# A change to a kernel

A Trainium2 kernel in Tile. Each change is traced through the code before it is run; then its result is given, and at the end why.

## The inputs

From the reference program:

~~~python
D_MODEL = 1024
BATCH = 1
SEQ = 256
DEPTH = 2
CHUNK = 64
MEM_LEN = 256
Q_BLOCK = 128
N_MIXERS = 2
DA_HEADS = 6
DA_HEAD_DIM = 64
DA_WIDTH = DA_HEADS * 2 * DA_HEAD_DIM
HG_HEADS = 6
HG_KEY_DIM = 128
HG_VAL_DIM = 128
HG_KEY_WIDTH = HG_HEADS * HG_KEY_DIM
HG_VAL_WIDTH = HG_HEADS * HG_VAL_DIM
MEM_HEADS = 4
MEM_HEAD_DIM = 64
MEM_WIDTH = MEM_HEADS * MEM_HEAD_DIM
MIX_WIDTH = DA_WIDTH + MEM_WIDTH
D_FF_DENSE = 2816
N_EXPERTS = 8
TOP_K = 2
D_FF_EXPERT = 3584
EPS = 1e-6
MASK_VALUE = -1e30
N_A = (DEPTH + 1) // 2
N_B = DEPTH // 2
kernel_name = "hybrid_diffattn_hgrn2_moe_trunk"
F32 = jnp.float32
_drawn_inputs = setup_inputs
def setup_inputs(seed: int = 0) -> dict:
    key = jax.random.key(seed)
    ks = iter(jax.random.split(key, 40))
    D = D_MODEL
    res = (2.0 * DEPTH) ** -0.5
    def nrm(shape, scale):
        return jax.random.normal(next(ks), shape, F32) * scale
    def gain(shape):
        return 1.0 + 0.02 * jax.random.normal(next(ks), shape, F32)
    return {
        "x": nrm((BATCH, SEQ, D), 1.0),
        "mem": nrm((BATCH, MEM_LEN, D), 1.0),
        "a_norm_mix": gain((N_A, D)),
        "a_w_in": nrm((N_A, D, 3 * DA_WIDTH + MEM_WIDTH), D ** -0.5),
        "a_lam_q1": nrm((N_A, DA_HEAD_DIM), 0.1),
        "a_lam_k1": nrm((N_A, DA_HEAD_DIM), 0.1),
        "a_lam_q2": nrm((N_A, DA_HEAD_DIM), 0.1),
        "a_lam_k2": nrm((N_A, DA_HEAD_DIM), 0.1),
        "a_subln": gain((N_A, 2 * DA_HEAD_DIM)),
        "a_mem_norm": gain((N_A, D)),
        "a_w_mem_kv": nrm((N_A, D, 2 * MEM_WIDTH), D ** -0.5),
        "a_w_out": nrm((N_A, MIX_WIDTH, D), MIX_WIDTH ** -0.5 * res),
        "b_norm_mix": gain((N_B, D)),
        "b_w_in": nrm((N_B, D, 2 * HG_KEY_WIDTH + 2 * HG_VAL_WIDTH + MEM_WIDTH), D ** -0.5),
        "b_lb_logits": nrm((N_B, HG_KEY_WIDTH), 0.5),
        "b_out_norm": gain((N_B, HG_VAL_DIM)),
        "b_mem_norm": gain((N_B, D)),
        "b_w_mem_kv": nrm((N_B, D, 2 * MEM_WIDTH), D ** -0.5),
        "b_w_out": nrm((N_B, HG_VAL_WIDTH + MEM_WIDTH, D), (HG_VAL_WIDTH + MEM_WIDTH) ** -0.5 * res),
        "dense_norm": gain((N_A, D)),
        "dense_w_gate_up": nrm((N_A, D, 2 * D_FF_DENSE), D ** -0.5),
        "dense_w_down": nrm((N_A, D_FF_DENSE, D), D_FF_DENSE ** -0.5 * res),
        "moe_norm": gain((N_B, D)),
        "moe_router": nrm((N_B, D, N_EXPERTS), D ** -0.5),
        "moe_w_gate_up": nrm((N_B, N_EXPERTS, D, 2 * D_FF_EXPERT), D ** -0.5),
        "moe_w_down": nrm((N_B, N_EXPERTS, D_FF_EXPERT, D), D_FF_EXPERT ** -0.5 * res),
        "final_norm": gain((D,)),
    }
def setup_inputs(seed=0):
    import zlib
    import numpy as np
    out = dict(_drawn_inputs(seed))
    spreads = {}
    factors = {'a_lam_k1': 3.43,
     'a_lam_q2': 3.707,
     'a_subln': 7.065,
     'a_mem_norm': 8.0,
     'b_norm_mix': 4.832,
     'b_out_norm': 24.296,
     'b_mem_norm': 27.337,
     'dense_norm': 4.795,
     'moe_norm': 11.164,
     'final_norm': 7.884}
    for name, (base, spread) in spreads.items():
        noise = np.random.default_rng([zlib.crc32(name.encode()), seed]).standard_normal(out[name].shape)
        drawn = base * np.exp(spread * noise) if base else spread * noise
        out[name] = __import__('jax').numpy.asarray(drawn.astype(out[name].dtype))
    for name, factor in factors.items():
        out[name] = (out[name] * factor).astype(out[name].dtype)
    return out
~~~

## The kernel

This version passes the check below. Parts that the changes do not touch are left out, as marked.

~~~python
import math
from contextlib import ExitStack
import numpy as np
import concourse.bass as bass
import concourse.tile as tile
from concourse import mybir
from concourse._compat import with_exitstack
F32 = mybir.dt.float32
F32R = mybir.dt.float32r
I32 = mybir.dt.int32
AF = mybir.ActivationFunctionType
ALU = mybir.AluOpType
AX = mybir.AxisListType
P = 128
D = 1024
S = 256
M = 256
KB = D // P
NH = 6
DW = 768
MH = 4
MD = 64
FFD = 2816
NE = 8
FFE = 3584
NJ = FFE // 512
CAP = 128
EPS = 1e-6
LAM0 = 0.8 - 0.6 * float(np.exp(-0.3 * 0))
SLOPES = [float(np.float32(2.0 ** (-8.0 * (i + 1) / NH))) for i in range(NH)]
BIG = 1e32
TINY = 2.0 ** -63
TW = 2048
C_ID, C_UP, C_ONE, C_IOTA, C_END = 0, 128, 256, 384, 512
T_DIST, T_END = 0, 384
R_SUB, R_ON, R_LAM, R_END = 0, 128, 256, 512
G_A, G_AM, G_D, G_B, G_BM, G_COLS = range(6)
RAW, RAW2, HL = 3, 6, 3
SB = 4
NT = 10 + 4 + 4 + 33 + 13 + 4
# ... lines 41 to 70 left out
def _kb(w, c0, n=256):
    return w[:, c0:c0 + n].reshape(KB, P, n).transpose(1, 0, 2)
def _stream(i):
    out = []
    def add(a):
        out.append(np.ascontiguousarray(a).reshape(P, TW))
# ... lines 77 to 102 left out
    def down(e, j):
        for h in range(2):
            add(dn[e, 512 * j:512 * j + 512, 512 * h:512 * h + 512].reshape(4, P, 512).transpose(1, 0, 2))
# ... lines 106 to 111 left out
class Weights:
    def __init__(self, nc, wts, pool, order, side=None):
        self.nc, self.wts, self.order, self.side = nc, wts, order, side
        self.pool, self.more = pool, None
        self.loads = self.splits = self.used = self.turn = 0
        self.raw, self.ready, self.late = [], [], []
    def load(self, parts=1):
        if self.loads >= len(self.order):
            return
        if self.more is None or self.turn % (RAW + RAW2) < RAW:
            raw = self.pool.tile([P, TW], F32, tag="raw", bufs=RAW, name="raw")
        else:
            raw = self.more.tile([P, TW], F32, tag="raw2", bufs=RAW2, name="raw2")
# ... lines 125 to 130 left out
    def issue(self):
        for dma in self.load() or ():
            dma()
    def split(self, parts=1):
# ... lines 135 to 139 left out
        hi = self.pool.tile([P, TW], F32R, tag="hi", bufs=HL, name="hi")
        lo = self.pool.tile([P, TW], F32R, tag="lo", bufs=HL, name="lo")
# ... lines 142 to 155 left out
    def catch_up(self):
        if self.late:
            self.late.pop(0)()
            self.issue()
    def next(self, held=0):
        while self.splits < min(self.used - held + HL, len(self.order)):
            self.split()
        while len(self.late) >= self.splits - self.used > 0:
            self.catch_up()
        self.used += 1
        return self.ready.pop(0)
class Side:
    def __init__(self):
        self.todo, self.n, self.at, self.base = [], 0, 0, 0
    def phase(self):
        self.base = self.at
    def add(self, pos, fn, *args):
        self.after(self.base + pos - self.at, fn, *args)
    def after(self, d, fn, *args):
        self.todo.append((self.at + d, self.n, fn, args))
        self.n += 1
    def tick(self):
        self.at += 1
        self.run(self.at)
    def run(self, upto=1 << 30):
        while self.todo:
            self.todo.sort(key=lambda x: x[:2])
            if self.todo[0][0] > upto:
                return
            _, _, fn, args = self.todo.pop(0)
            fn(*args)
@with_exitstack
def trunk(ctx, tc, xT_in, memT_in, wts, gcols, grows, rows, lbl, router, cst_in, tab_in, u_in, msk_in, out):
    nc = tc.nc
    V, A, T, G = nc.vector, nc.scalar, nc.tensor, nc.gpsimd
    def pool(name, side):
        return tc.tile_pool(name=name, bufs=1, side=side, reuse_waits="tile")
# ... lines 193 to 195 left out
    ps = ctx.enter_context(tc.tile_pool(name="ps", bufs=1, space=bass.MemoryType.PSUM))
    ctx.enter_context(tc.manual_schedule())
    def pa():
        return ps.tile([P, 512], F32, tag="a", bufs=3, name="pa")
    def pb():
        return ps.tile([P, 512], F32, tag="b", bufs=2, name="pb")
    def pc():
        return ps.tile([P, 512], F32, tag="c", bufs=3, name="pc")
    side = Side()
    W = Weights(nc, wts, wp, list(range(NT + NE * NJ * 6)), side)
# ... lines 206 to 212 left out
    W.order[NT:] = moe_order
    def mm3(o, sh, sl, mh, ml, first, last):
        T.matmul(o, lhsT=sh, rhs=mh, start=first, stop=False)
        T.matmul(o, lhsT=sh, rhs=ml, start=False, stop=False)
        T.matmul(o, lhsT=sl, rhs=mh, start=False, stop=last)
    def split(hi, lo, src):
        A.activation(hi, src, AF.Copy)
        V.tensor_tensor(out=lo, in0=src, in1=hi.bitcast(F32), op=ALU.subtract)
    def v2(o):
        return o.rearrange("p (a b) -> p a b", a=2)
    def rstd_of(ss, n, width):
        m = main.tile([P, 4], F32, name="meansq", bufs=4)
        r = main.tile([P, 4], F32, name="rstd", bufs=8)
        V.tensor_scalar(m[:, :width], ss, 1.0 / n, EPS, op0=ALU.mult, op1=ALU.add)
        G.tensor_tensor(out=r[:, :width], in0=m[:, :width], in1=nhalf[:, :width], op=ALU.pow)
        return r
    def scaled_blocks(hi, lo, xT, gi, ks):
        for k in ks:
            gk = gc[:, gi * KB + k:gi * KB + k + 1]
            A.activation(hi[:, k], xT[:, k], AF.Copy, scale=gk)
            V.scalar_tensor_tensor(lo[:, k], xT[:, k], gk, hi[:, k].bitcast(F32), op0=ALU.mult, op1=ALU.subtract)
    class Norm:
        def __init__(self):
            self.sq = {}
        def square(self, xT, ks):
            n = ks[0] // 2
            self.sq[n] = main.tile([P, 2, S], F32, name="sq", bufs=3)
            A.activation(self.sq[n], xT[:, ks[0]:ks[0] + 2], AF.Square)
        def sum(self, ks):
            n = ks[0] // 2
            if n:
                V.tensor_tensor(out=self.sq[n], in0=self.sq[n], in1=self.sq[n - 1], op=ALU.add)
        def reduce(self):
            self.o = pc()
            for h in range(2):
                for i in range(2):
                    T.matmul(self.o[:, i:i + 1], lhsT=self.sq[KB // 2 - 1][:, h, i * P:(i + 1) * P], rhs=one,
                             start=h == 0 and i == 0, stop=h == 1 and i == 1)
        def rsqrt(self):
            self.r = rstd_of(self.o[:, 0:2], D, 2)
        def diag(self):
            self.dg = main.tile([P, 2, P], F32, name="dg")
            for i in range(2):
                V.tensor_scalar(self.dg[:, i], ident, self.r[:, i:i + 1], None, op0=ALU.mult)
        def spread(self):
            o = pc()
            T.matmul(o[:, :S], lhsT=cst[:, C_ONE:C_ONE + P], rhs=self.dg.rearrange("p a b -> p (a b)"), start=True, stop=True)
            self.row = main.tile([P, S], F32, name="row", bufs=2)
            A.activation(self.row, o[:, :S], AF.Copy)
        def blocks(self, at, xT, ks):
            side.after(at, self.square, xT, ks)
            side.after(at + 2, self.sum, ks)
        def plan(self, at):
            for d, fn in ((0, self.reduce), (2, self.rsqrt), (5, self.diag), (7, self.spread)):
                side.after(at + d, fn)
    def hilo():
        return (main.tile([P, KB, S], F32R, tag="hh", name="hh"), main.tile([P, KB, S], F32R, tag="hl", name="hl"))
    ALLK = tuple(range(KB))
    def group(o, act, w, tok, b, ks, first, last):
        hh, hl = act
        wh, wl = w
        for n, k in enumerate(ks):
            if tok:
                c = slice(b * P, b * P + P)
                mm3(o[:, b], hh[:, k, c], hl[:, k, c], wh[:, k], wl[:, k], first and n == 0, last and n == len(ks) - 1)
            else:
                c = slice(b * P, b * P + P)
                mm3(o[:, b], wh[:, k, c], wl[:, k, c], hh[:, k], hl[:, k], first and n == 0, last and n == len(ks) - 1)
            if n % 2:
                side.tick()
    def taken(held=0):
        return tuple(t.rearrange("p (k n) -> p k n", k=KB) for t in W.next(held))
    def product(act, tok):
        w = taken()
        o = v2(pa())
        for b in range(2):
            group(o, act, w, tok, b, ALLK, True, True)
        return o
    def products_late(act, tok, early, n):
        ws = [taken(m) for m in range(n)]
        os = [v2(pa()) for _ in range(n)]
        late = [k for k in ALLK if k not in early]
        for o, w in zip(os, ws):
            for b in range(2):
                group(o, act, w, tok, b, early, b == 0, False)
        for o, w in zip(os, ws):
            for b in range(2):
                group(o, act, w, tok, b, late, False, b == 1)
        return os
    def times_row(dst, o, row):
        V.tensor_tensor(out=dst, in0=o, in1=row.unsqueeze(1).to_broadcast([P, 2, S]), op=ALU.mult)
    def times_col(dst, o, r):
        for i in range(2):
            A.activation(dst[:, i], o[:, i], AF.Copy, scale=r[:, i:i + 1])
    def transposed(hi, lo, m, k2):
        o = pc()
        for k in range(2):
            for i in range(2):
                c = (2 * k2 + k) * P
                T.transpose(out=o[:, k * S + i * P:k * S + i * P + P], in_=m[:, i, c:c + P], identity=ident)
        split(hi[:, 2 * k2:2 * k2 + 2].rearrange("p a b -> p (a b)"),
              lo[:, 2 * k2:2 * k2 + 2].rearrange("p a b -> p (a b)"), o)
    class Softmax:
        def maxima(self, pl, s, srcs, scale):
            self.pl, self.s, self.srcs, self.scale = pl, s, srcs, scale
            self.mx = pl.tile([P, 4], F32, name="mx", bufs=3)
            n = 0
            for src in srcs:
                V.tensor_reduce(out=self.mx[:, n:n + src.shape[1]], in_=src, axis=AX.X, op=ALU.max)
                n += src.shape[1]
            V.tensor_scalar(self.mx, self.mx, -scale, None, op0=ALU.mult)
        def exps(self):
            self.r = self.pl.tile([P, 4], F32, name="sm", bufs=4)
            n = 0
            for src in self.srcs:
                for m in range(src.shape[1]):
                    A.activation(self.s[:, n], src[:, m], AF.Exp, bias=self.mx[:, n:n + 1], scale=self.scale,
                                 accum_out=self.r[:, n:n + 1])
                    n += 1
        def invert(self):
            V.reciprocal(out=self.r, in_=self.r)
    class MemAttention(Softmax):
        def __init__(self, pl, nb, banks, i, mixed):
            self.pl, self.nb, self.banks, self.i, self.mixed, self.pT, self.om = pl, nb, banks, i, mixed, {}, {}
        def scores(self, qm, km):
            i = self.i
            self.o = [self.banks(), self.banks()]
            for h2 in range(2):
                for hh in range(2):
                    rs = slice(hh * MD, hh * MD + MD)
                    T.matmul(self.o[hh][:, h2 * M:(h2 + 1) * M], lhsT=qm[rs, h2, i * P:(i + 1) * P], rhs=km[rs, h2],
                             start=True, stop=True)
        def maximum(self):
            s = self.pl.tile([P, MH, M], F32, tag="s", bufs=self.nb, name="sm_s")
            self.maxima(self.pl, s, [v2(self.o[0]), v2(self.o[1])], MD ** -0.5)
        def turn(self, hh):
            pt = pc()
            for h2 in range(2):
                for m in range(2):
                    n = h2 * 2 + m
                    T.transpose(out=pt[:, n * P:(n + 1) * P], in_=self.s[:, hh * 2 + h2, m * P:(m + 1) * P], identity=ident)
            self.pT[hh] = self.pl.tile([P, 4, P], F32, name="pT", bufs=2)
            A.activation(self.pT[hh].rearrange("p a b -> p (a b)"), pt, AF.Copy)
        def values(self, hh, vm):
            om = pc()
            for h2 in range(2):
                h = h2 * 2 + hh
                for m in range(2):
                    T.matmul(om[:, h2 * MD:(h2 + 1) * MD], lhsT=self.pT[hh][:, h2 * 2 + m], rhs=vm[:, m, h * MD:(h + 1) * MD],
                             start=m == 0, stop=m == 1)
            self.om[hh] = om
        def scaled(self, hh):
            V.tensor_tensor(out=self.mixed[:, self.i, DW:].rearrange("p (h2 hh d) -> p h2 hh d", h2=2, hh=2)[:, :, hh],
                            in0=self.om[hh][:, :P].rearrange("p (h d) -> p h d", h=2),
                            in1=self.r[:, 2 * hh:2 * hh + 2].unsqueeze(2).to_broadcast([P, 2, MD]), op=ALU.mult)
        def plan(self, at, qm, km, vm):
            side.add(at, self.scores, qm, km)
            side.add(at + 2, self.maximum)
            side.add(at + 5, self.exps)
            side.add(at + 9, self.invert)
            for hh in range(2):
                side.add(at + 9 + 2 * hh, self.turn, hh)
                side.add(at + 12 + 2 * hh, self.values, hh, vm)
                side.add(at + 13 + 2 * hh, self.scaled, hh)
    gc = keep.tile([P, G_COLS * KB], F32, name="gc")
    xT = main.tile([P, KB, S], F32, tag="xT", name="xT")
    cst = keep.tile([P, C_END], F32, name="cst")
    rw = main.tile([P, R_END], F32, name="rw")
    ident = cst[:, C_ID:C_ID + P]
    nhalf = keep.tile([P, 4], F32, name="nhalf")
    V.memset(nhalf, -0.5)
    one = keep.tile([P, 1], F32, name="one")
    V.memset(one, 1.0)
    memT = keep.tile([P, KB, S], F32, tag="x", name="memT")
    nc.sync.dma_start(gc, gcols)
    with pool("ta", "right") as ta:
        tab = ta.tile([P, T_END], F32, name="tab")
# ... lines 390 to 398 left out
        lg = main.tile([P, NH], F32, name="lg")
        nc.sync.dma_start(lg, lbl)
        wr = keep.tile([P, KB, NE], F32, name="wr")
# ... lines 402 to 406 left out
        nx, nm = Norm(), Norm()
# ... lines 408 to 411 left out
        lam = ta.tile([P, 4], F32, name="lam")
        lb = main.tile([P, 3, NH], F32, name="lb")
        sub = ta.tile([P, P], F32, name="sub")
        qT = ta.tile([P, 6, S], F32, name="qT")
        kT = ta.tile([P, 6, S], F32, name="kT")
        vt = ta.tile([P, 2, DW], F32, name="vt")
        qm = ta.tile([P, 2, S], F32, name="qm")
        mixed = main.tile([P, 2, D], F32, tag="mixed", name="mixed")
        def scalars():
            ljunk = ta.tile([P, 64], F32, name="ljunk")
            for n in range(2):
                a = rw[:, R_LAM + n * 128:R_LAM + n * 128 + 64]
                b = rw[:, R_LAM + n * 128 + 64:R_LAM + n * 128 + 128]
                V.scalar_tensor_tensor(ljunk, a, 1.0, b, op0=ALU.mult, op1=ALU.mult, accum_out=lam[:, n:n + 1])
            A.activation(lam[:, 0:2], lam[:, 0:2], AF.Exp)
            V.scalar_tensor_tensor(lam[:, 2:3], lam[:, 1:2], -LAM0, lam[:, 0:1], op0=ALU.add, op1=ALU.subtract)
            V.tensor_scalar(sub, rw[:, R_SUB:R_SUB + P], 1.0 - LAM0, None, op0=ALU.mult)
        def lower():
            V.tensor_tensor(out=lb[:, 0], in0=lg, in1=lg, op=ALU.subtract)
            A.activation(lb[:, 0], lb[:, 0], AF.Exp)
            V.reciprocal(out=lb[:, 1], in_=lb[:, 0])
            V.tensor_tensor(out=lb[:, 0], in0=lb[:, 0], in1=lb[:, 1], op=ALU.mult)
            V.tensor_tensor(out=lb[:, 1], in0=lb[:, 0], in1=lb[:, 0], op=ALU.subtract)
            V.tensor_scalar(lb[:, 2], lb[:, 1], -1.0, 1.0, op0=ALU.mult, op1=ALU.add)
        class DiffAttention(Softmax):
            def __init__(self, t, i):
                self.t, self.i, self.nk = t, i, P * (i + 1)
            def scores(self):
                t, i, nk = self.t, self.i, self.nk
                self.o = [pb(), pb()]
                for h in range(2):
                    c = slice(h * nk, h * nk + nk)
                    for m in range(2):
                        rs = slice(m * 64, m * 64 + 64)
                        T.matmul(self.o[m][:, c], lhsT=qT[rs, 2 * t + h, i * P:(i + 1) * P], rhs=kT[rs, 2 * t + h, :nk],
                                 start=True, stop=True)
            def biased(self):
                t, i, nk = self.t, self.i, self.nk
                tb = tab[:, 0:128] if i == 0 else tab[:, 128:384]
                s = ta.tile([P, 4, S], F32, tag="s", bufs=SB, name="s")[:, :, :nk]
                for h in range(2):
                    for m in range(2):
                        V.scalar_tensor_tensor(s[:, 2 * h + m], tb, -8.0 * SLOPES[2 * t + h],
                                               self.o[m][:, h * nk:h * nk + nk], op0=ALU.mult, op1=ALU.add)
                self.maxima(ta, s, [s], 0.125)
            def combine(self):
                s, r = self.s, self.r
                self.invert()
                rl = ta.tile([P, 4], F32, name="rl", bufs=2)
                V.tensor_scalar(rl, r, lam[:, 2:3], None, op0=ALU.mult)
                for h in range(2):
                    V.tensor_scalar(s[:, 2 * h + 1], s[:, 2 * h + 1], rl[:, 2 * h + 1:2 * h + 2], None, op0=ALU.mult)
                    V.scalar_tensor_tensor(s[:, 2 * h], s[:, 2 * h], r[:, 2 * h:2 * h + 1], s[:, 2 * h + 1],
                                           op0=ALU.mult, op1=ALU.add)
            def turn(self):
                i, nk = self.i, self.nk
                pt = pc()
                for h in range(2):
                    for k in range(i + 1):
                        n = h * (i + 1) + k
                        T.transpose(out=pt[:, n * P:(n + 1) * P], in_=self.s[:, 2 * h, k * P:(k + 1) * P], identity=ident)
                self.aT = ta.tile([P, 2 * i + 2, P], F32, name=f"aT{i}", bufs=3)
                A.activation(self.aT, pt[:, :2 * nk].rearrange("p (a b) -> p a b", a=2 * i + 2), AF.Copy)
            def values(self):
                t, i = self.t, self.i
                self.o = pc()
                for h in range(2):
                    c = (2 * t + h) * P
                    for k in range(i + 1):
                        T.matmul(self.o[:, h * P:(h + 1) * P], lhsT=self.aT[:, h * (i + 1) + k], rhs=vt[:, k, c:c + P],
                                 start=k == 0, stop=k == i)
                self.ss = ta.tile([P, 2], F32, name="ss2", bufs=3)
                junk = ta.tile([P, P], F32, name="junk")
                for h in range(2):
                    A.activation(junk, self.o[:, h * P:(h + 1) * P], AF.Square, accum_out=self.ss[:, h:h + 1])
            def rms(self):
                self.r2 = rstd_of(self.ss, P, 2)
            def norm(self):
                t, i = self.t, self.i
                for h in range(2):
                    V.scalar_tensor_tensor(mixed[:, i, (2 * t + h) * P:(2 * t + h + 1) * P], self.o[:, h * P:(h + 1) * P],
                                           self.r2[:, h:h + 1], sub, op0=ALU.mult, op1=ALU.mult)
            def plan(self, p, v):
                i = self.i
                for pos, fn in ((p, self.scores), (p + 2, self.biased), (p + 5 + 2 * i, self.exps),
                                (p + 9 + 3 * i, self.combine), (p + 12 + 4 * i, self.turn), (v, self.values),
                                (v + 3, self.rms), (v + 6, self.norm)):
                    side.add(pos, fn)
        ma = [None, None]
        kmv = [[kp.tile([P, 2, M], F32, name=f"{c}{n}") for c in ("km", "vm")] for n, kp in ((0, ta), (1, main))]
        def mem_scaled(n, ks):
            if ma[n] is None:
                ma[n] = ta.tile([P, KB, S], F32R, name="mh"), ta.tile([P, KB, S], F32R, name="ml")
            scaled_blocks(*ma[n], memT, (G_AM, G_BM)[n], ks)
        for k in range(0, KB, 2):
            nm.blocks(24 + k, memT, (k, k + 1))
        nx.plan(8)
        nm.plan(34)
        side.add(10, scalars)
        side.add(12, lower)
        for u, p0 in enumerate((18, 27, 36, 45, 54, 63)):
            DiffAttention(u // 2, u % 2).plan(p0, 82 + 8 * (u // 2) + 2 * (u % 2))
        for n, p0 in ((0, 34), (1, 74)):
            for k in range(0, KB, 2):
                side.add(p0 + 2 * k, mem_scaled, n, (k, k + 1))
        for i in range(2):
            MemAttention(ta, SB, pb, i, mixed).plan(74 + 6 * i, qm, *kmv[0])
        first = product(act, False)
        o = product(act, False)
        times_row(qT[:, 0:2], first, nx.row)
        times_row(kT[:, 0:2], o, nx.row)
        for t in range(1, 3):
            for dst in (qT, kT):
                times_row(dst[:, 2 * t:2 * t + 2], product(act, False), nx.row)
        def mem_kv(n):
            times_row(kmv[n][0], product(ma[n], False), nm.row)
            times_col(kmv[n][1], product(ma[n], True), nm.r)
        mem_kv(0)
        times_row(qm, product(act, False), nx.row)
        for t in range(3):
            times_col(vt[:, :, t * 256:(t + 1) * 256], product(act, True), nx.r)
        oact = hilo()
        for k2, p0 in ((3, 98), (0, 97), (1, 101), (2, 109)):
            side.add(p0, transposed, *oact, mixed, k2)
        mem_kv(1)
        side.run()
    with pool("td", "right") as td:
        nd = Norm()
        act = (td.tile([P, KB, S], F32R, name="dh"), td.tile([P, KB, S], F32R, name="dl"))
        def residual(t, o):
            ks = (2 * t, 2 * t + 1)
            V.tensor_tensor(out=xT[:, ks[0]:ks[0] + 2], in0=o, in1=xT[:, ks[0]:ks[0] + 2], op=ALU.add)
            scaled_blocks(*act, xT, G_D, ks)
            nd.blocks(1, xT, ks)
        os = products_late(oact, False, (0, 1, 2, 3, 4, 5), 1)
        residual(0, os[0])
        for t in range(1, 4):
            residual(t, product(oact, False))
        side.phase()
        nd.plan(5)
        def ff(first=False):
            sg = td.tile([P, 2, S], F32, name="sg", bufs=2)
            if first:
                og = products_late(act, False, (0, 1, 2, 3, 4, 5), 1)[0]
                ou = product(act, False)
                times_row(sg, og, nd.row)
                A.activation(sg, sg, AF.Silu)
            else:
                times_row(sg, product(act, False), nd.row)
                side.after(2, A.activation, sg, sg, AF.Silu)
                ou = product(act, False)
            up = td.tile([P, 2, S], F32, name="up", bufs=2)
            times_row(up, ou, nd.row)
            V.tensor_tensor(out=up, in0=up, in1=sg, op=ALU.mult)
            ah = td.tile([P, 2, S], F32R, name="ah", bufs=2)
            al = td.tile([P, 2, S], F32R, name="al", bufs=2)
            split(ah, al, up)
            return ah, al
        def ff_down(n, a):
            wh, wl = (t.rearrange("p (f n) -> p f n", f=2) for t in W.next())
            last = n == FFD // 256 - 1
            for c in range(KB):
                for f in range(2):
                    mm3(acc[c // 2][:, c % 2 * S:(c % 2 + 1) * S], wh[:, f, c * P:(c + 1) * P], wl[:, f, c * P:(c + 1) * P],
                        a[0][:, f], a[1][:, f], n == 0 and f == 0 and c % 2 == 0, last and f == 1 and c % 2 == 1)
                side.tick()
        prev = ff(True)
        acc = [pb(), pb(), pc(), pc()]
        for n in range(1, FFD // 256):
            cur = ff()
            ff_down(n - 1, prev)
            prev = cur
        ff_down(FFD // 256 - 1, prev)
        act = hilo()
        nb = Norm()
        side.phase()
        for c in range(4):
            ks = (2 * c, 2 * c + 1)
            sl = xT[:, 2 * c:2 * c + 2]
            V.tensor_tensor(out=sl, in0=v2(acc[c]), in1=sl, op=ALU.add)
            scaled_blocks(*act, xT, G_B, ks)
            nb.blocks(1 + c, xT, ks)
        nb.plan(8)
    with pool("th", "right") as th:
        uc = th.tile([P, 9, P], F32R, name="uc")
        G.dma_start(uc, u_in.rearrange("p (l t) -> p l t", l=9))
        msk = th.tile([P, 7, 64], I32, name="msk")
        nc.gpsimd.dma_start(msk, msk_in.rearrange("p (l t) -> p l t", l=7))
        sig = th.tile([P, NH, S], F32, tag="sg", name="sig")
        kT = th.tile([P, NH, S], F32, name="kT")
        qT = th.tile([P, NH, S], F32, name="qT")
        qm = th.tile([P, 2, S], F32, name="qm")
        fh = th.tile([P, 2, NH, P], F32R, name="fh")
        fl = th.tile([P, 2, NH, P], F32R, name="fl")
        zb = [th.tile([P, 512], F32, name=f"zb{n}") for n in range(2)]
        turn = [0]
        def forget(t, o):
            fz = th.tile([P, 2, S], F32, name="fz")
            times_row(fz, o, nb.row)
            sl = slice(2 * t, 2 * t + 2)
            def gates():
                A.activation(sig[:, sl], fz, AF.Sigmoid)
                A.activation(kT[:, sl], fz, AF.Sigmoid, scale=-1.0)
            def keys():
                V.tensor_scalar(sig[:, sl], sig[:, sl], TINY, None, op0=ALU.max)
                for h in (2 * t, 2 * t + 1):
                    V.tensor_scalar(kT[:, h], kT[:, h], lb[:, 2, h:h + 1], None, op0=ALU.mult)
            side.after(2, gates)
            side.after(5, keys)
        def output_gate(t, o):
            for i in range(2):
                A.activation(gs[:, i, 2 * t:2 * t + 2].rearrange("p h t -> p (h t)"), o[:, i], AF.Sigmoid,
                             scale=nb.r[:, i:i + 1])
            def silu():
                for i in range(2):
                    sl = gs[:, i, 2 * t:2 * t + 2].rearrange("p h t -> p (h t)")
                    V.scalar_tensor_tensor(sl, o[:, i], nb.r[:, i:i + 1], sl, op0=ALU.mult, op1=ALU.mult)
                sl = gs[:, :, 2 * t:2 * t + 2].rearrange("p i h t -> p i h t")
                for i in range(2):
                    V.tensor_tensor(out=sl[:, i], in0=sl[:, i],
                                    in1=rw[:, R_ON:R_ON + P].unsqueeze(1).to_broadcast([P, 2, P]), op=ALU.mult)
            side.after(3, silu)
        def logs():
            for h in range(NH):
                A.activation(sig[:, h], sig[:, h], AF.Ln, bias=lb[:, 1, h:h + 1], scale=lb[:, 2, h:h + 1])
        def turn_logs(h2):
            o = pc()
            for i in range(2):
                for hh in range(2):
                    n = i * 2 + hh
                    T.transpose(out=o[:, n * P:(n + 1) * P], in_=sig[:, 2 * h2 + hh, i * P:(i + 1) * P], identity=ident)
            split(fh[:, :, 2 * h2:2 * h2 + 2], fl[:, :, 2 * h2:2 * h2 + 2], o.rearrange("p (i h t) -> p i h t", i=2, h=2))
        def turn_x(i, k4):
            o = pc()
            for k in range(4):
                T.transpose(out=o[:, k * P:(k + 1) * P], in_=xT[:, 4 * k4 + k, i * P:(i + 1) * P], identity=ident)
            A.activation(x[:, i, k4 * 512:(k4 + 1) * 512], o, AF.Copy)
        class Hgrn:
            def __init__(self, g):
                self.g = g
                self.z, self.o = {}, {}
            def decay(self, n):
                if n == 0:
                    self.e = [main.tile([P, 4, 2, 2, P], F32, tag="xT", name="e0")]
                elif n == 4:
                    self.e.append(th.tile([P, 4, 2, 2, P], F32, name="e1"))
# ... lines 658 to 666 left out
            def qk(self):
                return (t[:, 2 * self.g:2 * self.g + 2].rearrange("p h t -> p (h t)") for t in (qT, kT))
            def diagonal(self):
                q2, k2 = self.qk()
                self.at = th.tile([P, 4, P], F32, name="att", bufs=2)
                o = pc()
                for n in range(4):
                    T.matmul(o[:, n * P:(n + 1) * P], lhsT=k2[:, n * P:(n + 1) * P], rhs=q2[:, n * P:(n + 1) * P],
                             start=True, stop=True)
                V.tensor_tensor(out=self.at, in0=o.rearrange("p (n t) -> p n t", n=4),
                                in1=ident.unsqueeze(1).to_broadcast([P, 4, P]), op=ALU.mult)
            def decayed(self, l):
                b = 1 << l
                q2, k2 = self.qk()
                z = zb[turn[0]]
                turn[0] ^= 1
                za = th.tile([P, S], F32, name="za", bufs=2)
                def part(t, half):
                    return t.rearrange("p (n two b) -> p n two b", two=2, b=b)[:, :, half]
                el = self.e[l // 4][:, l % 4].rearrange("p h i t -> p (h i t)")
                V.tensor_tensor(out=za.rearrange("p (n b) -> p n b", b=b), in0=part(q2, 1), in1=part(el, 1), op=ALU.mult)
                V.tensor_tensor(out=part(z, 0), in0=part(k2, 0), in1=part(el, 0), op=ALU.mult)
                self.z[l] = z, za
            def level(self, l):
                z, za = self.z[l]
                self.o[l] = o = pc()
                if l < 7:
                    for n in range(4):
                        T.matmul(o[:, n * 64:(n + 1) * 64], lhsT=z[:, n * P:(n + 1) * P], rhs=za[:, n * 64:(n + 1) * 64],
                                 start=True, stop=True)
                else:
                    for hh in range(2):
                        T.matmul(o[:, hh * P:(hh + 1) * P], lhsT=z[:, hh * S:hh * S + P], rhs=za[:, hh * P:(hh + 1) * P],
                                 start=True, stop=True)
            def merge(self, l):
                b = 1 << l
                o = self.o[l]
                if l < 7:
                    av = self.at.rearrange("p m (n two b) -> p m n two b", two=2, b=b)[:, :, :, 1]
                    V.copy_predicated(av, msk[:, l].rearrange("p (n b) -> p n b", b=b).unsqueeze(1).to_broadcast([P, 4, 64 // b, b]),
                                      o[:, :S].rearrange("p (m n b) -> p m n b", m=4, b=b))
                else:
                    self.a7 = th.tile([P, 2, P], F32, name="a7")
                    A.activation(self.a7, v2(o[:, :2 * P]), AF.Copy)
            def outer(self):
                o = self.ov = pc()
# ... lines 713 to 719 left out
                self.ss = th.tile([P, 4], F32, name="ss4", bufs=2)
                junk = main.tile([P, P], F32, tag="dg", name="junk")
                for n in range(4):
                    A.activation(junk, o[:, n * P:(n + 1) * P], AF.Square, accum_out=self.ss[:, n:n + 1])
            def rms(self):
                self.r = rstd_of(self.ss, P, 4)
            def norm(self):
                for n in range(4):
                    i, h = n // 2, 2 * self.g + n % 2
                    V.scalar_tensor_tensor(mixed[:, i, h * P:(h + 1) * P], self.ov[:, n * P:(n + 1) * P], self.r[:, n:n + 1],
                                           gs[:, i, h], op0=ALU.mult, op1=ALU.mult)
            def plan(self, at, step, out_at):
                for n in range(8):
                    side.add(at + n, self.decay, n)
                side.add(at + 5, self.diagonal)
                for l in range(8):
                    p0 = at + 7 + int(step * l)
                    side.add(p0, self.decayed, l)
                    side.add(p0 + 2, self.level, l)
                    side.add(p0 + 3, self.merge, l)
                side.add(out_at, self.outer)
                side.add(out_at + 2, self.rms)
                side.add(out_at + 5, self.norm)
# ... lines 743 to 750 left out
        hg = [Hgrn(g) for g in range(3)]
        for g, (p0, v0) in enumerate(((62, 90), (75, 98), (88, 109))):
            hg[g].plan(p0, 1.4, v0)
        first = products_late(act, False, (0, 1, 2, 3, 4, 5), 1)[0]
        second = product(act, False)
        x = keep.tile([P, 2, D], F32, tag="x", name="x")
        forget(0, first)
        forget(1, second)
        forget(2, product(act, False))
        mixed = main.tile([P, 2, D], F32, tag="mixed", name="mixed")
        gs = th.tile([P, 2, NH, P], F32, name="gs")
        for t in range(3):
            output_gate(t, product(act, True))
        times_row(qm, product(act, False), nb.row)
        for i in range(2):
            MemAttention(th, 2, pa, i, mixed).plan(57 + 8 * i, qm, *kmv[1])
        for t in range(3):
            times_row(qT[:, 2 * t:2 * t + 2], product(act, False), nb.row)
        vt = th.tile([P, 2, DW], F32, tag="sg", name="vt")
        for t in range(3):
            times_col(vt[:, :, t * 256:(t + 1) * 256], product(act, True), nb.r)
        side.run(side.base + 107)
        oact = hilo()
        for k2 in (3, 0, 1):
            transposed(*oact, mixed, k2)
        ws = [taken(n) for n in range(2)]
        os = [v2(pa()) for _ in range(2)]
        for o, w in zip(os, ws):
            for b in range(2):
                group(o, oact, w, True, b, (6, 7, 0, 1, 2, 3), b == 0, False)
        side.run(side.base + 120)
        transposed(*oact, mixed, 2)
    W.more = ctx.enter_context(pool("raw2", "right"))
    W.turn = 0
    mo = ctx.enter_context(pool("mo", "left"))
    grow = mo.tile([P, D], F32, name="grow")
    nc.scalar.dma_start(grow, bass.AP(tensor=grows.tensor, offset=grows.offset, ap=[[0, P], [1, D]]))
    hh = main.tile([P, 2, D], F32R, tag="xT", name="mh")
    ss = mo.tile([P, 2, 4], F32, name="ss8")
    o_lg = pb()
    low = mo.tile([P, NE, NE], F32, name="low")
    V.memset(low, 0.0)
    for e in range(1, NE):
        V.memset(low[:, e, 0:e], 1.0)
    def route_x(t, o):
        cs_ = slice(t * 256, (t + 1) * 256)
        V.tensor_tensor(out=x[:, :, cs_], in0=o, in1=x[:, :, cs_], op=ALU.add)
        xg = mo.tile([P, 2, 256], F32, tag="ahm", name="xg", bufs=2)
        V.tensor_tensor(out=xg, in0=x[:, :, cs_], in1=grow[:, cs_].unsqueeze(1).to_broadcast([P, 2, 256]), op=ALU.mult)
        junk = mo.tile([P, 512], F32, tag="sgm", bufs=2, name="junk")[:, :256]
        for i in range(2):
            A.activation(junk, x[:, i, cs_], AF.Square, accum_out=ss[:, i, t:t + 1])
        return xg
    def route_turn(t, xg):
        o = pc()
        for k in range(2):
            for i in range(2):
                n = k * 2 + i
                T.transpose(out=o[:, n * P:(n + 1) * P], in_=xg[:, i, k * P:(k + 1) * P], identity=ident)
        xgT = mo.tile([P, 4, P], F32, tag="alm", name="xgT", bufs=2)
        A.activation(xgT.rearrange("p a b -> p (a b)"), o, AF.Copy)
        return xgT
    def route_mm(t, xgT):
        for k in range(2):
            for i in range(2):
                T.matmul(o_lg[:, i * NE:(i + 1) * NE], lhsT=xgT[:, k * 2 + i], rhs=wr[:, 2 * t + k],
                         start=t == 0 and k == 0 and i == 0, stop=t == 3 and k == 1 and i == 1)
    def route_split(t, xg):
        cs_ = slice(t * 256, (t + 1) * 256)
        split(hh[:, :, cs_], hl[:, :, cs_], xg)
    turned = {}
    def route_a(t, xg):
        turned[t] = route_turn(t, xg)
        route_split(t, xg)
    def route_b(t):
        route_mm(t, turned[t])
    hl = main.tile([P, 2, D], F32R, tag="mixed", name="ml")
# ... lines 828 to 838 left out
    s2 = mo.tile([P, 2], F32, name="s2")
    V.tensor_reduce(out=s2, in_=ss, axis=AX.X, op=ALU.add)
    rx = rstd_of(s2, D, 2)
    lg = mo.tile([P, 2, NE], F32, name="lgm")
    V.tensor_tensor(out=lg, in0=o_lg[:, :2 * NE].rearrange("p (i e) -> p i e", i=2),
                    in1=rx[:, 0:2].unsqueeze(2).to_broadcast([P, 2, NE]), op=ALU.mult)
    gt = mo.tile([P, 2, NE, NE], F32, tag="g", bufs=2, name="gt")
    eq = mo.tile([P, 2, NE, NE], F32, tag="g", bufs=2, name="eq")
    sel = mo.tile([P, 2, NE], F32, name="sel")
    rank = mo.tile([P, 2, NE], F32, name="rank")
    lj = lg.unsqueeze(2).to_broadcast([P, 2, NE, NE])
    le = lg.unsqueeze(3).to_broadcast([P, 2, NE, NE])
    V.tensor_tensor(out=gt, in0=lj, in1=le, op=ALU.is_gt)
    V.tensor_tensor(out=eq, in0=lj, in1=le, op=ALU.is_equal)
    V.tensor_tensor(out=eq, in0=eq, in1=low.unsqueeze(1).to_broadcast([P, 2, NE, NE]), op=ALU.mult)
    V.tensor_tensor(out=gt, in0=gt, in1=eq, op=ALU.add)
    V.tensor_reduce(out=rank, in_=gt, axis=AX.X, op=ALU.add)
    V.tensor_scalar(sel, rank, 1.5, None, op0=ALU.is_lt)
# ... lines 857 to 863 left out
    pos = mo.tile([P, 2, NE], F32, name="pos")
# ... lines 865 to 867 left out
    class Gather:
        def __init__(self, e, pos, cr):
            self.e, self.pos, self.cr = e, pos, cr
        def onehot(self):
            self.g = mo.tile([P, 2, P], F32R, name="g", bufs=2)
            for i in range(2):
                V.tensor_scalar(self.g[:, i], iota, self.pos[:, i, self.e:self.e + 1], None, op0=ALU.is_equal)
            self.x = main.tile([P, 2, KB, P], F32R, tag="hh" if self.e % 2 == 0 else "hl", name="xs")
        def rows(self, q):
            n, k4 = divmod(q, 2)
            src = (hh, hl)[n]
            o = pc()
            for k in range(4):
                c = (4 * k4 + k) * P
                for i in range(2):
                    T.matmul(o[:, k * P:(k + 1) * P], lhsT=src[:, i, c:c + P], rhs=self.g[:, i], start=i == 0, stop=i == 1)
            A.activation(self.x[:, n, 4 * k4:4 * k4 + 4].rearrange("p a b -> p (a b)"), o, AF.Copy)
        def scales(self):
            o = pc()
            for i in range(2):
                T.transpose(out=o[:, i * P:(i + 1) * P], in_=self.g[:, i].bitcast(F32), identity=ident)
            for i in range(2):
                T.matmul(o[:, 2 * P:2 * P + 2], lhsT=self.g[:, i].bitcast(F32), rhs=self.cr[:, i, self.e],
                         start=i == 0, stop=i == 1)
            self.gT = mo.tile([P, 2, P], F32R, name="gT", bufs=2)
            A.activation(self.gT, v2(o[:, :2 * P]), AF.Copy)
            self.cs = mo.tile([P, 2], F32, name="cs", bufs=2)
            A.activation(self.cs, o[:, 2 * P:2 * P + 2], AF.Copy)
        def steps(self):
            return [self.onehot] + [lambda q=q: self.rows(q) for q in range(4)] + [self.scales]
    cr = mo.tile([P, 2, NE, 2], F32, name="cr")
# ... lines 899 to 902 left out
    mx = mo.tile([P, 2], F32, name="mxm")
    V.tensor_reduce(out=mx, in_=lg, axis=AX.X, op=ALU.max)
    comb = mo.tile([P, 2, NE], F32, name="comb")
    den = mo.tile([P, 2], F32, name="den")
    V.tensor_tensor(out=comb, in0=lg, in1=mx.unsqueeze(2).to_broadcast([P, 2, NE]), op=ALU.subtract)
    A.activation(comb, comb, AF.Exp)
    V.tensor_tensor(out=comb, in0=comb, in1=sel, op=ALU.mult)
    V.tensor_reduce(out=den, in_=comb, axis=AX.X, op=ALU.add)
    V.reciprocal(out=den, in_=den)
    V.tensor_tensor(out=den, in0=den, in1=rx[:, 0:2], op=ALU.mult)
    V.tensor_tensor(out=cr[:, :, :, 0], in0=comb, in1=den.unsqueeze(2).to_broadcast([P, 2, NE]), op=ALU.mult)
    V.tensor_tensor(out=cr[:, :, :, 1], in0=sel, in1=rx[:, 0:2].unsqueeze(2).to_broadcast([P, 2, NE]), op=ALU.mult)
    most = mo.tile([P, 1], F32, name="most")
    mosti = mo.tile([P, 1], I32, name="mosti")
    V.tensor_reduce(out=most, in_=o2[:, :NE], axis=AX.X, op=ALU.max)
    V.tensor_copy(mosti, most)
    def expert_tile(o, xs, k0, w, first, last):
        wh, wl = (t.rearrange("p (k n) -> p k n", k=4) for t in w)
        for k in range(4):
            mm3(o, xs[:, 0, k0 + k], xs[:, 1, k0 + k], wh[:, k], wl[:, k], first and k == 0, last and k == 3)
    class Unit:
        def __init__(self, ga, j, y):
            self.ga, self.j, self.y = ga, j, y
        def gate(self, h, w):
            if h == 0:
                self.og = pa()
            expert_tile(self.og, self.ga.x, 4 * h, w, h == 0, h == 1)
        def silu(self):
            self.sg = mo.tile([P, 512], F32, name="sgm", bufs=2)
            A.activation(self.sg, self.og, AF.Silu, scale=self.ga.cs[:, 1:2])
        def up(self, h, w):
            if h == 0:
                self.ou = pa()
            expert_tile(self.ou, self.ga.x, 4 * h, w, h == 0, h == 1)
        def mul(self):
            V.scalar_tensor_tensor(self.sg, self.ou, self.ga.cs[:, 0:1], self.sg, op0=ALU.mult, op1=ALU.mult)
        def turn(self):
            o = pc()
            for f in range(4):
                T.transpose(out=o[:, f * P:(f + 1) * P], in_=self.sg[:, f * P:(f + 1) * P], identity=ident)
            self.a = mo.tile([P, 4, P], F32R, name="ahm", bufs=2), mo.tile([P, 4, P], F32R, name="alm", bufs=2)
            split(*(t.rearrange("p a b -> p (a b)") for t in self.a), o)
        def down(self, c, w):
            if self.j == 0:
                self.y.append(pb())
            wh, wl = (t.rearrange("p (f n) -> p f n", f=4) for t in w)
            for f in range(4):
                mm3(self.y[c], self.a[0][:, f], self.a[1][:, f], wh[:, f], wl[:, f],
                    self.j == 0 and f == 0, self.j == NJ - 1 and f == 3)
    class Scatter:
        def __init__(self, ga, y):
            self.ga, self.y, self.s = ga, y, {}
        def split(self, c):
            self.s[c] = mo.tile([P, 512], F32R, name="yh", bufs=2), mo.tile([P, 512], F32R, name="yl", bufs=2)
            split(*self.s[c], self.y[c])
        def add(self, c, i):
            yh, yl = self.s[c]
            o = pc()
            T.matmul(o, lhsT=self.ga.gT[:, i], rhs=yh, start=True, stop=False)
            T.matmul(o, lhsT=self.ga.gT[:, i], rhs=yl, start=False, stop=True)
            sl = x[:, i, c * 512:(c + 1) * 512]
            V.tensor_tensor(out=sl, in0=o, in1=sl, op=ALU.add)
# ... lines 965 to 1018 left out
        V.tensor_scalar(pos, pos, float(CAP), None, op0=ALU.subtract)
# ... lines 1020 to 1025 left out
    grow = mo.tile([P, D], F32, name="grow")
    nc.scalar.dma_start(grow, bass.AP(tensor=grows.tensor, offset=grows.offset + D, ap=[[0, P], [1, D]]))
    res = main.tile([P, 2, D], F32, tag="xT", name="res")
    s2 = mo.tile([P, 2], F32, name="s2")
# ... lines 1030 to 1035 left out
def kernel(**inputs):
# ... lines 1037 to 1056 left out
    args = [nc.dram_tensor(k, v.shape, mybir.dt.from_np(v.dtype), kind="ExternalInput").ap() for k, v in arrays.items()]
    out = nc.dram_tensor("out_0", (S, D), F32, kind="ExternalOutput").ap()
# ... lines 1059 to 1063 left out
~~~

## The check

Each version is built for the chip and then run in the instruction-level simulator with its race detector on. The run must end, and the outputs must be finite and agree with the reference within bounds. A version can fail by a data race, a semaphore race, a deadlock, NaN or inf, wrong values, a read of memory that it has not written, or a refusal by the build. The simulator fills memory that was never written with NaN and refuses most reads of bytes that still belong to an earlier tile. Tile gives a tile its slot at its first write; tiles of one tag take their slots in the order in which the code first writes them, while other ready work may be reordered; a deadlock over slots is found when the kernel is built.

## Change 1, to the kernel above

~~~diff
--- before.py
+++ after.py
@@ -288,16 +288,13 @@
         for b in range(2):
             group(o, act, w, tok, b, ALLK, True, True)
         return o
-    def products_late(act, tok, early, n):
+    def products_staged(act, tok, stages, n):
         ws = [taken(m) for m in range(n)]
         os = [v2(pa()) for _ in range(n)]
-        late = [k for k in ALLK if k not in early]
-        for o, w in zip(os, ws):
-            for b in range(2):
-                group(o, act, w, tok, b, early, b == 0, False)
-        for o, w in zip(os, ws):
-            for b in range(2):
-                group(o, act, w, tok, b, late, False, b == 1)
+        for m, ks in enumerate(stages):
+            for o, w in zip(os, ws):
+                for b in range(2):
+                    group(o, act, w, tok, b, ks, m == 0 and b == 0, m == len(stages) - 1 and b == 1)
         return os
     def times_row(dst, o, row):
         V.tensor_tensor(out=dst, in0=o, in1=row.unsqueeze(1).to_broadcast([P, 2, S]), op=ALU.mult)
@@ -505,24 +502,20 @@
             scaled_blocks(*ma[n], memT, (G_AM, G_BM)[n], ks)
         for k in range(0, KB, 2):
             nm.blocks(24 + k, memT, (k, k + 1))
-        nx.plan(8)
+        nx.plan(12)
         nm.plan(34)
         side.add(10, scalars)
         side.add(12, lower)
-        for u, p0 in enumerate((18, 27, 36, 45, 54, 63)):
+        for u, p0 in enumerate((26, 34, 42, 50, 58, 66)):
             DiffAttention(u // 2, u % 2).plan(p0, 82 + 8 * (u // 2) + 2 * (u % 2))
         for n, p0 in ((0, 34), (1, 74)):
             for k in range(0, KB, 2):
                 side.add(p0 + 2 * k, mem_scaled, n, (k, k + 1))
         for i in range(2):
-            MemAttention(ta, SB, pb, i, mixed).plan(74 + 6 * i, qm, *kmv[0])
-        first = product(act, False)
-        o = product(act, False)
-        times_row(qT[:, 0:2], first, nx.row)
-        times_row(kT[:, 0:2], o, nx.row)
-        for t in range(1, 3):
-            for dst in (qT, kT):
-                times_row(dst[:, 2 * t:2 * t + 2], product(act, False), nx.row)
+            MemAttention(ta, SB, pb, i, mixed).plan(77 + 7 * i, qm, *kmv[0])
+        os = [product(act, False) for _ in range(3)]
+        for n in range(6):
+            times_row((qT, kT)[n % 2][:, n // 2 * 2:n // 2 * 2 + 2], os[n] if n < 3 else product(act, False), nx.row)
         def mem_kv(n):
             times_row(kmv[n][0], product(ma[n], False), nm.row)
             times_col(kmv[n][1], product(ma[n], True), nm.r)
@@ -543,17 +536,15 @@
             V.tensor_tensor(out=xT[:, ks[0]:ks[0] + 2], in0=o, in1=xT[:, ks[0]:ks[0] + 2], op=ALU.add)
             scaled_blocks(*act, xT, G_D, ks)
             nd.blocks(1, xT, ks)
-        os = products_late(oact, False, (0, 1, 2, 3, 4, 5), 1)
-        residual(0, os[0])
-        for t in range(1, 4):
-            residual(t, product(oact, False))
+        os = products_staged(oact, False, ((0, 1, 2, 3), (6, 7), (4, 5)), 2)
+        for t in range(4):
+            residual(t, os[t] if t < 2 else product(oact, False))
         side.phase()
-        nd.plan(5)
+        nd.plan(7)
         def ff(first=False):
             sg = td.tile([P, 2, S], F32, name="sg", bufs=2)
             if first:
-                og = products_late(act, False, (0, 1, 2, 3, 4, 5), 1)[0]
-                ou = product(act, False)
+                og, ou = products_staged(act, False, ((0, 1, 2, 3), (4, 5), (6, 7)), 2)
                 times_row(sg, og, nd.row)
                 A.activation(sg, sg, AF.Silu)
             else:
@@ -575,6 +566,16 @@
                     mm3(acc[c // 2][:, c % 2 * S:(c % 2 + 1) * S], wh[:, f, c * P:(c + 1) * P], wl[:, f, c * P:(c + 1) * P],
                         a[0][:, f], a[1][:, f], n == 0 and f == 0 and c % 2 == 0, last and f == 1 and c % 2 == 1)
                 side.tick()
+                if last and c % 2:
+                    settle(c // 2)
+        act_b = hilo()
+        nb = Norm()
+        def settle(c):
+            ks = (2 * c, 2 * c + 1)
+            sl = xT[:, 2 * c:2 * c + 2]
+            V.tensor_tensor(out=sl, in0=v2(acc[c]), in1=sl, op=ALU.add)
+            scaled_blocks(*act_b, xT, G_B, ks)
+            nb.blocks(8 - c, xT, ks)
         prev = ff(True)
         acc = [pb(), pb(), pc(), pc()]
         for n in range(1, FFD // 256):
@@ -582,16 +583,9 @@
             ff_down(n - 1, prev)
             prev = cur
         ff_down(FFD // 256 - 1, prev)
-        act = hilo()
-        nb = Norm()
+        act = act_b
         side.phase()
-        for c in range(4):
-            ks = (2 * c, 2 * c + 1)
-            sl = xT[:, 2 * c:2 * c + 2]
-            V.tensor_tensor(out=sl, in0=v2(acc[c]), in1=sl, op=ALU.add)
-            scaled_blocks(*act, xT, G_B, ks)
-            nb.blocks(1 + c, xT, ks)
-        nb.plan(8)
+        nb.plan(11)
     with pool("th", "right") as th:
         uc = th.tile([P, 9, P], F32R, name="uc")
         G.dma_start(uc, u_in.rearrange("p (l t) -> p l t", l=9))
@@ -751,12 +745,12 @@
         hg = [Hgrn(g) for g in range(3)]
         for g, (p0, v0) in enumerate(((62, 90), (75, 98), (88, 109))):
             hg[g].plan(p0, 1.4, v0)
-        first = products_late(act, False, (0, 1, 2, 3, 4, 5), 1)[0]
-        second = product(act, False)
+        first, second = products_staged(act, False, ((0, 1, 2, 3), (4, 5), (6, 7)), 2)
+        third = product(act, False)
         x = keep.tile([P, 2, D], F32, tag="x", name="x")
         forget(0, first)
         forget(1, second)
-        forget(2, product(act, False))
+        forget(2, third)
         mixed = main.tile([P, 2, D], F32, tag="mixed", name="mixed")
         gs = th.tile([P, 2, NH, P], F32, name="gs")
         for t in range(3):
~~~

### Trace

1. The hunks in order.
 - `products_late` becomes `products_staged`: `taken(m)`, `pa` banks (bufs 3), start/stop flags per stage.
 - `nx.plan(8)` becomes 12, and the DiffAttention starts become 26, 34, 42, 50, 58, 66. These touch `sq`, `dg`, `row`, `pb`, `s`, `aT0/1`.
 - Memory attention moves from `plan(74 + 6 * i)` to `plan(77 + 7 * i)`: `pb`, `s`, `pT`, `mixed[:, i, DW:]`.
 - Three q/k products are now held before the first `times_row`.
 - In `td` there are two staged products and `nd.plan(7)`. `settle` runs inside the last `ff_down`, and `act_b`/`nb` are made early.
 - In `th` there are two staged products plus `third`, and `nb.plan(11)`.

2. Flags in `products_staged`. At m=0, b=0, n=0 the start flag clears the bits of the whole 2 KiB bank. b=1 has no start, finds its columns clear and overwrites. The Trainium skill's PSUM page states that rule. Later stages never start, and stop falls on the last stage with b=1. The three stage lists used each cover k 0 to 7 once. The sums are complete.

3. Weight slots for n=2. With `used`=u, `taken(0)` splits up to u+3. `taken(1)` splits up to (u+1)-1+3 = u+3, so nothing new is split. Two tiles are held and one is ready, which fits HL=3. The omitted part of `split` cannot be judged.

4. Tick counts. `group` ticks once per two k, so a product gives 2×4 = 8 ticks. A two-product staged call gives 8+4+4 = 16.

5. First phase, q/k. Three products end at tick 24 and fill exactly three `pa` banks. `nx` runs reduce at 12, rsqrt 14, diag 17 and spread 19, so `nx.row` exists at 24. The loop drains n=0,1,2 before product n=3 takes a bank. Destinations are n=0 `qT[:,0:2]`, n=3 `kT[:,2:4]`, n=5 `kT[:,4:6]`, the old order. Scores for t=0 come at 26 (written at 24), for t=1 at 42 (`kT` written at 32), and for t=2 at 58 (`kT` written at 48). Every read follows its write.

6. Do slots rotate too early? `s` (4 slots) is first written at 28, 36, 44, 52, 60, 68, 79, 86. Last reads are at 38, 50, 54, 66, 70, 82, 88, 95. The fifth write at 60 needs the first released at 38; the eighth at 86 needs the fourth released at 66. `aT0` turns at 38, 54, 70 and `aT1` at 50, 66, 82, with three slots each, and values come at 82 to 100. `pb` pairs are taken at 66, 77, 84 and read at 68, 79, 86. None of these collides.

7. Inputs of the memory attention. Six q/k products end at 48, `mem_kv(0)` at 64, `qm` at 72, and `vt` at 80, 88, 96. Scores at 77 read `qm` from 72, and values at 77+12 = 89 read `vm` from 64. The inputs are in place.

8. Are its outputs in time for their consumer? `scaled` sits at `at + 13 + 2 * hh`. For i=0, at=77, it runs at 90 and 92. For i=1, at=84, it runs at 97 (hh=0) and 99 (hh=1). The consumer line lies outside the diff: `for k2, p0 in ((3, 98), (0, 97), (1, 101), (2, 109))` with `side.add(p0, transposed, *oact, mixed, k2)`. So k2=3 runs at 98. `transposed` reads `m[:, i, c:c + P]` with c = 6·128 = 768 and 7·128 = 896, for both i, which is all of `mixed[:, 1, 768:1024]`.

9. Who wrote those columns by 98? The view `"p (h2 hh d) -> p h2 hh d"` with `[:, :, hh]` gives hh=1 the columns 832 to 895 and 960 to 1023. For i=1 they are written only by `scaled(1)` at 99. DiffAttention's `norm` writes columns below 768 only. The old numbers gave at=80 and scaled at 93 and 95, both before 98.

10. Could the side queue reverse this? Both entries use `side.add` under the same base, since no `side.phase()` is printed between them. `run` sorts by position then number, and tick 98 stops before an entry at 99. Registration of `transposed` happens at tick 96 (12 products), so 99 has not yet run. The last `mem_kv(1)` spans ticks 97 to 112, so both fire in it, the transpose first.

11. What does the transpose find? `mixed = main.tile(..., tag="mixed")` is the first printed tile of that tag, and no memset of it is printed. The T.transpose for i=1 reads 64-column halves never written. Dependencies are taken in trace order, so the later `scaled(1)` becomes a write after that read and no wait can supply the value. The other transposes are sound: k2=0 at 97 needs norms at 88 and 90, k2=1 at 101 needs 96 and 98, and k2=2 at 109 needs 104 and 106.

12. `td` phase. After `side.phase()` the last square is at +1 and its sum at +3. `nd` reduces at +7 and spreads at +14, inside the 16 ticks of the first staged call. `acc` takes its banks after that. `act_b` takes the `hh`/`hl` slots only at its first write in `settle`, after all reads of `oact`.

13. `settle(c // 2)` runs after odd c of the last `ff_down`, when both halves of that bank have had f=1. With A the tick count at its start, settles fall at A+2, 4, 6, 8, squares at A+10, 11, 12, 13 and sums at A+12 to A+15. From the base A+8, `nb` reduces at +11 and spreads at +18, and `nb.row` is read at +24 in `forget`. `first`, `second` and `third` fill three `pa` banks and drain before the next product. This part holds.

14. Weighing. One fault stands: `transposed` for k2=3 at 98 precedes `scaled` hh=1, i=1 at 99, so never-written bytes of `mixed` are read. It is fixed by trace order and so met on every schedule. NaN downstream would only be its consequence. The forecast is a failure by reading unwritten memory.

Verdict before the run: it reads memory that it has not written, or goes out of bounds (chance of passing: 4 in 100).

### Result

The version produced NaN or inf.

~~~text
NonfiniteError: pc_1297 has 16384 nan elements, 25%
~~~

## Trying a fix

Step 9 found it. pc_1297 is the bank of the k2=3 transpose: for i=1, both k give 64 unwritten rows of 128 columns, so 2×64×128 = 16384 of 65536, the 25%. The shift to 77 + 7 * i set it off; moving this one read past 99 suffices.

~~~diff
--- before.py
+++ after.py
@@ -525,5 +525,5 @@
             times_col(vt[:, :, t * 256:(t + 1) * 256], product(act, True), nx.r)
         oact = hilo()
-        for k2, p0 in ((3, 98), (0, 97), (1, 101), (2, 109)):
+        for k2, p0 in ((3, 100), (0, 97), (1, 101), (2, 109)):
             side.add(p0, transposed, *oact, mixed, k2)
         mem_kv(1)
~~~

At 100 every write of columns 768 to 1023 is traced, the last at 99. The new point adds a `pc` bank beside those of the DiffAttention values from 98 and 100, so three of three are in use, as at 101 already. The k2=3 blocks are still split before `side.run()` ends and `td` reads them. The remaining risk is a fault in `td` or `th` that the NaN hid; the recount of `sq`, `pa` and `fz` there shows none. Chance of passing: 90 in 100.

The patched version passed the check.

The run confirms that the read now follows the last write, and that the third `pc` bank at 100 starves nothing. The patched version was not run on a chip. The patch cures the fault. It keeps every line of the change and moves the `k2=3` transpose from tick 98, where it also stood before the change, to tick 100. By the code's order, `77 + 6 * i` for memory attention would also put the last write at 98, ahead of the old read. No run tested that.

## Why change 1 failed

The rule that decides the case comes from the check's text: memory that was never written holds NaN. The order comes from the code. A write issued after the read becomes a write after that read, and no wait can supply its value. Before the change the same read was protected only by the numbers, since the last `scaled` stood at 95.

A chip would be harmed too (not run): the parts of `oact` made from those columns would come from leftover bytes, whatever they held, and go into the output projection.

The trace in hindsight. The forecast was right about the cause in steps 8 to 11. The form it took is NaN in a PSUM tile. Step 14 treats that as secondary ("NaN downstream would only be its consequence"), yet NaN is what the check reported.

Step 6 has false numbers for memory attention. `maximum` only reads the `pb` banks, and its `s` tile is first written by `exps` at `at + 5`, so at 82 and 89 and not at 79 and 86. The same `exps` reads the `pb` banks again, so their last reads are at 82 and 89 too. The conclusion of step 6 stands: the next `pb` pair is taken at 84, after 82, and the seventh and eighth `s` tiles need slots released at 54 and 66.

The patched version keeps everything else, so its pass bears out the conclusions of steps 2 to 7, 12 and 13 for the simulator, including step 3, which left the omitted part of `split` open. The trace stopped short of counting the elements that would be NaN.

To carry over. When a change shifts the start of a planned producer in a tick-driven side queue, recompute its last write, including the last `i` and `hh`, and compare it with every consumer position, including those that the diff leaves alone. At equal positions the entry registered first runs first.
